# A change to a kernel

A Trainium2 kernel in raw Bass for eight cores. Each change is traced through the code before it is run; then its result is given, and at the end why.

## The inputs

From the reference program:

~~~python
D_MODEL = 1024
BATCH = 8
SEQ = 2048
DEPTH = 1
DEC_BATCH = 128
DEC_SEQ = 8
PAST_LEN = 16384
CONV_W = 4
LRU_WIDTH = D_MODEL
LRU_BLOCKS = 8
LRU_BLOCK = LRU_WIDTH // LRU_BLOCKS
LRU_C = 8.0
GDN_HEADS = 8
GDN_DK = 128
GDN_DV = 128
GDN_KEY_W = GDN_HEADS * GDN_DK
GDN_VAL_W = GDN_HEADS * GDN_DV
GDN_QKV_W = 2 * GDN_KEY_W + GDN_VAL_W
GDN_CHUNK = 64
NORM_EPS = 1e-6
IN_SPLITS = (LRU_WIDTH, LRU_WIDTH, GDN_QKV_W, GDN_VAL_W, GDN_HEADS, GDN_HEADS, D_MODEL, D_MODEL)
IN_WIDTH = sum(IN_SPLITS)
def setup_inputs(seed: int = 0) -> dict:
    key = jax.random.key(seed)
    ks = jax.random.split(key, 24)
    f32 = jnp.float32
    nrm = lambda k, shape, s: jax.random.normal(k, shape, f32) * s
    a_u = jax.random.uniform(ks[14], (DEPTH, LRU_WIDTH), f32, 0.9, 0.999)
    dt = jnp.exp(jax.random.uniform(ks[17], (DEPTH, GDN_HEADS), f32, np.log(0.001), np.log(0.1)))
    return {
        "x_prompt": nrm(ks[0], (BATCH, SEQ, D_MODEL), 1.0),
        "x_sample": nrm(ks[1], (DEC_BATCH, DEC_SEQ, D_MODEL), 1.0),
        "state_lru_conv": nrm(ks[2], (DEPTH, DEC_BATCH, CONV_W - 1, LRU_WIDTH), 1.0),
        "state_lru_h": nrm(ks[3], (DEPTH, DEC_BATCH, LRU_WIDTH), 0.5),
        "state_gdn_conv": nrm(ks[4], (DEPTH, DEC_BATCH, CONV_W - 1, GDN_QKV_W), 1.0),
        "state_gdn_S": nrm(ks[5], (DEPTH, DEC_BATCH, GDN_HEADS, GDN_DK, GDN_DV), 0.1),
        "norm_pre": 1.0 + nrm(ks[6], (DEPTH, D_MODEL), 0.05),
        "norm_post": 1.0 + nrm(ks[7], (DEPTH, D_MODEL), 0.05),
        "w_in": nrm(ks[8], (DEPTH, D_MODEL, IN_WIDTH), D_MODEL ** -0.5),
        "lru_conv_w": nrm(ks[9], (DEPTH, CONV_W, LRU_WIDTH), CONV_W ** -0.5),
        "lru_conv_b": nrm(ks[10], (DEPTH, LRU_WIDTH), 0.02),
        "lru_wa": nrm(ks[11], (DEPTH, LRU_BLOCKS, LRU_BLOCK, LRU_BLOCK), LRU_BLOCK ** -0.5),
        "lru_ba": nrm(ks[12], (DEPTH, LRU_WIDTH), 0.02),
        "lru_wx": nrm(ks[13], (DEPTH, LRU_BLOCKS, LRU_BLOCK, LRU_BLOCK), LRU_BLOCK ** -0.5),
        "lru_bx": nrm(ks[15], (DEPTH, LRU_WIDTH), 0.02),
        "lru_a_logit": jnp.log(a_u) - jnp.log1p(-a_u),
        "gdn_conv_w": nrm(ks[16], (DEPTH, CONV_W, GDN_QKV_W), CONV_W ** -0.5),
        "gdn_A_log": jnp.log(jax.random.uniform(ks[18], (DEPTH, GDN_HEADS), f32, 1.0, 16.0)),
        "gdn_dt_bias": dt + jnp.log(-jnp.expm1(-dt)),
        "gdn_norm_w": 1.0 + nrm(ks[19], (DEPTH, GDN_DV), 0.05),
        "w_br_lru": nrm(ks[20], (DEPTH, LRU_WIDTH, D_MODEL), LRU_WIDTH ** -0.5),
        "w_br_gdn": nrm(ks[21], (DEPTH, GDN_VAL_W, D_MODEL), GDN_VAL_W ** -0.5),
        "w_out": nrm(ks[22], (DEPTH, D_MODEL, D_MODEL), D_MODEL ** -0.5),
    }
~~~

## The kernel

This version passes the check below. Parts that the changes do not touch are left out, as marked.

~~~python
import numpy as np
import concourse.bass as bass
import concourse.mybir as mybir
from concourse.bass_utils import run_bass_kernel_spmd
from contextlib import ExitStack
F32 = mybir.dt.float32
BF16 = mybir.dt.bfloat16
F32R = mybir.dt.float32r
AF = mybir.ActivationFunctionType
ALU = mybir.AluOpType
NCORES = 8
D = 1024
KC = 8
NT = 17
TT = NT * 128
EPS = 1e-6
NV = 169
V_NPRE, V_LCW, V_LCB, V_LBA, V_LBX, V_LAL, V_GCW, V_GNW = 0, 8, 40, 48, 56, 64, 72, 168
SEGS = [(0, 512), (512, 1024), (1024, 1536), (1536, 2048), (2048, 2176)]
# ... lines 20 to 25 left out
    def up(self, ins, by=1):
        ins.then_inc(self.sem, by)
        self.n += by
        return self.n
class Eng:
    def __init__(self, e, seen):
        self.e = e
        self.seen = seen
    def wait_ge(self, sig, value):
        if value > self.seen.get(sig, 0):
            self.e.wait_ge(sig.sem, sig.base + value)
            self.seen[sig] = value
def levels(k):
    return 7 if k % 5 < 4 else 3
def gdn_order():
    when = []
    def put(t, *task):
        when.append((t, len(when), task))
    starts, burst = [], []
    tp = tc = th = 0.0
    ends = [(0.0, 0.0)] * 3
    for k in range(20):
        full = k % 5 < 4
# ... lines 49 to 55 stand in the diff
        tp += 36.0 * f
        tc = starts[-1][1] + 1.2 * (len(half) - 1) + 2.4 * (2 * levels(k) + 1 if full else 7)
# ... lines 58 to 69 left out
    for k in range(20):
        s = k % 5
        full = s < 4
# ... lines 73 to 108 stand in the diff
            put(t, "tr", k, x)
# ... lines 110 to 169 left out
def lru_order():
    when = []
    def put(t, *task):
        when.append((t, len(when), task))
    at = [23.0 * (i // 5) + 5.2 * (i % 5) for i in range(42)]
    for i in range(40):
        g, s = i // 5, i % 5
        t, t1 = at[i], at[i + 1]
# ... lines 178 to 180 left out
        put(t1 + 1.8, "cv", g, s)
# ... lines 182 to 189 stand in the diff
    for g in range(8):
# ... lines 191 to 195 left out
        for h in range(2):
            put(t + 11.6 + 0.2 * h, "sq", g, h)
            put(t + 12.8 + 2.4 * h, "bm", g, h)
            put(t + 15.0 + 2.8 * h, "sc", g, h)
# ... lines 200 to 207 stand in the diff
        self.nc = bass.Bass("TRN2", target_bir_lowering=False)
        self.st = ExitStack()
        self.nsb = 0
        self.live, self.idle = [], []
        self.seen = {e: {} for e in ("pe", "act", "dve", "pool", "sp")}
    def sig(self, name):
        if self.idle:
            s = Sig(name, *self.idle.pop())
        else:
            s = Sig(name, self.st.enter_context(self.nc.semaphore(name)), 0)
        self.live.append(s)
        return s
    def dsig(self, name):
        return Sig(name, self.st.enter_context(self.nc.semaphore(name)), 0)
    def end_phase(self):
        self.idle += [(s.sem, s.base + s.n) for s in self.live]
        self.live = []
    def sb(self, ph, name, shape, dt=F32):
        self.nsb += 1
        return ph.enter_context(self.nc.sbuf_tensor("s%d_%s" % (self.nsb, name), shape, dt))
    def bank(self, i, a=0, b=512):
        return self.pst[i // 2][:, (i % 2) * 512 + a:(i % 2) * 512 + b]
    def bank16(self, i):
        return self.pst[i // 2][:, (i % 2) * 512:(i % 2) * 512 + 512].bitcast(BF16)
    def xsrc(self, i):
        return self.xp[i * 128:(i + 1) * 128, :] if i < 16 else self.xs
    def ydst(self, i):
        return self.yp[i * 128:(i + 1) * 128, :] if i < 16 else self.ys
    def build(self):
        nc, st = self.nc, self.st
        with st:
            self.io()
            self.pst = [st.enter_context(nc.psum_tensor("ps%d" % i, [128, 1024], F32)) for i in range(4)]
# ... lines 241 to 249 left out
            with ExitStack() as ph:
                self.phase_gdn(ph)
                self.end_phase()
# ... lines 253 to 262 stand in the diff
                self.end_phase()
# ... lines 264 to 273 left out
        self.vecs_d, self.npost_d = i("vecs", [128, NV]), i("npost", [1, D])
        self.alog_d, self.dtb_d = i("alog", [1, 8]), i("dtb", [1, 8])
        self.winr, self.wba_d = i("winr", [64, 128, KC, 128]), i("wba", [128, KC, 16])
        self.wa_d, self.wx_d = i("wa", [128, 8, 128]), i("wx", [128, 8, 128])
        self.wbl_d, self.wbg_d = i("wbl", [8, 128, KC, 128]), i("wbg", [8, 128, KC, 128])
        self.wout_d = i("wout", [128, KC, D])
        self.grow_d = [nc.dram_tensor("grow%d" % a, [48, TT], BF16, kind="Internal").ap() for a in range(2)]
        self.yp, self.ys = o("yp", [2048, D]), o("ys", [128, D])
        self.o_plc, self.o_plh = o("o_plc", [3, D]), o("o_plh", [1, D])
        self.o_pgc, self.o_pgs = o("o_pgc", [3, 3072]), o("o_pgs", [8, 128, 128])
        self.o_slc, self.o_slh = o("o_slc", [48, D]), o("o_slh", [16, D])
        self.o_sgc, self.o_sgs = o("o_sgc", [48, 3072]), o("o_sgs", [16, 8, 128, 128])
    def persistent(self):
        st, sb = self.st, self.sb
        self.vecs = sb(st, "vecs", [128, NV])
        self.idf, self.idb = sb(st, "idf", [128, 128]), sb(st, "idb", [128, 128], BF16)
        self.onesb = sb(st, "onesb", [128, 2], BF16)
        self.ustr, self.ustr_b = sb(st, "ustr", [128, 128]), sb(st, "ustrb", [128, 128])
        self.W = [[sb(st, "w%d_%d" % (j, hh), [128, KC, 128], BF16) for j in range(4)] for hh in range(2)]
        self.w_in = [[self.dsig("w_in%d_%d" % (hh, j)) for j in range(4)] for hh in range(2)]
# ... lines 294 to 296 left out
        self.lcT, self.h0T, self.gcT = sb(st, "lcT", [128, 8, 48]), sb(st, "h0T", [128, 8, 16]), sb(st, "gcT", [128, 24, 51])
        self.xn, self.gdn_out = sb(st, "xn", [128, KC, TT], BF16), sb(st, "gdn_out", [128, KC, TT], BF16)
# ... lines 299 to 301 left out
        self.stg_lc, self.stg_lh = sb(st, "stg_lc", [128, 8, 51]), sb(st, "stg_lh", [128, 8, 17])
    def load_w(self, e, hh, j, src):
        self.w_in[hh][j].up(e.dma_start(out=self.W[hh][j][:], in_=src), 16)
    def early(self, ph):
        sb = self.sb
# ... lines 307 to 311 left out
        nc, sb = self.nc, self.sb
# ... lines 313 to 319 left out
        stp, stc, dv, av = self.sig("state_psum"), self.sig("state_copied"), self.sig("const_dve"), self.sig("const_act")
        with nc.Block() as block:
            @block.sync
            def _(e):
                q = Eng(e, self.seen["sp"])
                loaded.up(e.dma_start(out=self.vecs[:], in_=self.vecs_d), 16)
                loaded.up(e.dma_start(out=alog[:], in_=self.alog_d.broadcast_to([128, 8])), 16)
                loaded.up(e.dma_start(out=self.dtb[:], in_=self.dtb_d.broadcast_to([128, 8])), 16)
                st_in.up(e.dma_start(out=tmp[:, 0:D], in_=self.slc), 16)
                st_in.up(e.dma_start(out=tmp[:, D:D + 3072], in_=self.sgc), 16)
                st_in.up(e.dma_start(out=tmp2[:], in_=self.slh), 16)
                q.wait_ge(loaded, 48)
# ... lines 332 to 361 left out
            def _(e):
                q = Eng(e, self.seen["pe"])
                q.wait_ge(masks, 1)
                blkp.up(e.matmul(self.bank(0, 0, 128), lhsT=selT[:], rhs=selT[:], start=True, stop=True))
                q.wait_ge(st_in, 48)
                for b in range(4):
                    for g in range(8):
                        c = (b * 8 + g) * 128
                        i = e.transpose(out=self.bank(1 + b, g * 48, g * 48 + 48), in_=tmp[:, c:c + 128], identity=self.idf[0:48, 0:48])
                    stp.up(i)
                for g in range(8):
                    i = e.transpose(out=self.bank(5, g * 16, g * 16 + 16), in_=tmp2[:, g * 128:(g + 1) * 128], identity=self.idf[0:16, 0:16])
                stp.up(i)
            @block.vector
            def _(e):
                q = Eng(e, self.seen["dve"])
                q.wait_ge(blkp, 1)
                blks.up(e.tensor_copy(out=blk[:], in_=self.bank(0, 0, 128)))
                q.wait_ge(loaded, 48)
                dv.up(e.tensor_scalar(out=self.hb[:], in0=self.vecs[:, V_LBA:V_LBA + 16], scalar1=0.5, scalar2=None, op0=ALU.mult))
                q.wait_ge(av, 3)
                dv.up(e.tensor_scalar(out=self.hc[:], in0=clru[:], scalar1=-4.0, scalar2=None, op0=ALU.mult))
                dv.up(e.tensor_scalar(out=self.negA[:], in0=alog[:], scalar1=-1.0, scalar2=None, op0=ALU.mult))
                for b in range(4):
                    q.wait_ge(stp, b + 1)
                    dst = self.lcT[:] if b == 0 else self.gcT[:, (b - 1) * 8:b * 8, 3:51]
                    stc.up(e.tensor_copy(out=dst, in_=self.bank(1 + b, 0, 384).rearrange("p (g s) -> p g s", s=48)))
                q.wait_ge(stp, 5)
                stc.up(e.tensor_scalar(out=self.h0T[:], in0=self.bank(5, 0, 128).rearrange("p (g s) -> p g s", s=16), scalar1=2.0, scalar2=None,
                                       op0=ALU.mult))
            @block.scalar
            def _(e):
                q = Eng(e, self.seen["act"])
                q.wait_ge(loaded, 48)
                av.up(e.activation(out=clru[:], in_=self.vecs[:, V_LAL:V_LAL + 8], func=AF.Exp, scale=-1.0))
                q.wait_ge(av, 1)
                av.up(e.activation(out=clru[:], in_=clru[:], func=AF.Ln, bias=1.0))
                q.wait_ge(av, 2)
                av.up(e.activation(out=alog[:], in_=alog[:], func=AF.Exp))
    def phase_a(self, ph):
        nc, sb = self.nc, self.sb
        NB = 4
        xt = [sb(ph, "xt%d" % i, [128, D]) for i in range(NB)]
        x16 = [sb(ph, "x16_%d" % i, [128, D], BF16) for i in range(NB)]
        junk, ss = sb(ph, "junk", [128, D], BF16), sb(ph, "ssA", [128, NT])
# ... lines 407 to 414 left out
        rs, av = self.sig("x_rstd"), self.sig("a_act")
# ... lines 416 to 420 left out
            def _(e):
                q = Eng(e, self.seen["sp"])
                for i in range(NT):
                    q.wait_ge(x16s, i - NB + 1)
                    xin[i % NB].up(e.dma_start(out=xt[i % NB][:], in_=self.xsrc(i)), 16)
                for a in range(2):
                    q.wait_ge(rcp, 3 * a + 3)
                    row_out.up(e.dma_start(out=self.grow_d[a], in_=gst[a][:]), 16)
                q.wait_ge(row_out, 32)
            @block.gpsimd
            def _(e):
                wba_in.up(e.dma_start(out=wba[:], in_=self.wba_d), 16)
                ones6.up(e.memset(g6[0][:, :, :, 0:3], 1.0))
                ones6.up(e.memset(g6[1][:, :, :, 3:6], 1.0))
# ... lines 435 to 534 left out
    def phase_gdn(self, ph):
        nc, sb, sig = self.nc, self.sb, self.sig
        order = gdn_order()
        V = self.vecs
        num, S, units, wides = {}, {}, [], []
        for task in order:
# ... lines 541 to 548 left out
            if nm in ("proj", "conv", "ssum", "dec", "ont"):
                wides.append(task)
        uidx = {u: i for i, u in enumerate(units)}
        wide = {task: i for i, task in enumerate(wides)}
# ... lines 553 to 559 stand in the diff
        zbuf = [sb(ph, "gzb%d" % i, [128, 516], F32R) for i in range(3)]
# ... lines 561 to 567 stand in the diff
        nlam = [sb(ph, "gnl%d" % i, [128, 4, 2]) for i in range(3)]
        kt, vr = ([sb(ph, "g%s%d" % (n, i), [128, 4, 128], BF16) for i in range(2)] for n in ("kt", "vr"))
        gD, gS = ([sb(ph, "g%s%d" % (n, i), [128, 4, 128]) for i in range(2)] for n in ("D", "S"))
        kg = [sb(ph, "gkg%d" % i, [128, 4, 128], BF16) for i in range(2)]
        py = [[sb(ph, "gpy%d_%d" % (j, i), [128, 4, 2, 128], BF16) for j in range(2)] for i in range(2)]
# ... lines 573 to 579 left out
        on, junk = sb(ph, "gon", [128, 4, 128], BF16), sb(ph, "gjk", [128, 2, 128], BF16)
# ... lines 581 to 588 left out
        v_q, v_s32, dv, av, lv_ = sig("gram_q"), sig("s32"), sig("gdn_dve"), sig("gdn_act"), sig("gdn_pool")
        def done(*task):
            return S[task[0]], num[task]
# ... lines 592 to 599 left out
        def ntok(k):
            return SEGS[seg(k)][1] - SEGS[seg(k)][0]
# ... lines 602 to 637 left out
        def wide_read(o):
            if o[0] == "proj":
                return zdone(*o[1:]) if o[3] < 3 else done("silu", *o[1:])
# ... lines 641 to 647 stand in the diff
        def wbank(task):
            return wide[task] % 2
# ... lines 650 to 658 left out
        def zcopy(q, task, copy, count):
# ... lines 660 to 662 left out
            q.wait_ge(*done("proj", k, hh, j))
            q.wait_ge(S["conv"], ci - 2)
# ... lines 665 to 675 left out
        with nc.Block() as block:
# ... lines 677 to 702 left out
            def _(e):
# ... lines 704 to 710 left out
                for task in order:
# ... lines 712 to 726 left out
                    elif nm == "hs":
# ... lines 728 to 730 left out
                        q.wait_ge(*done("zin", k, hh, j))
                        S[nm].up(e.tensor_copy(out=halo[:, hh * 3 + j, 0:3], in_=z[:, 512:515]))
                    elif nm == "sqr":
                        hh, j = task[2:]
                        c = kq[k % 3][:, 0:nb(k) if seg(k) < 4 else 1, hh, 1 - j, :]
                        q.wait_ge(*done("silu", k, hh, j))
                        if k >= 1:
                            q.wait_ge(*done("ssum", k - 1))
                        S[nm].up(e.tensor_tensor(out=v3(sqb[hh][j][:, 0:ntok(k)]), in0=c, in1=c, op=ALU.mult))
# ... lines 740 to 746 stand in the diff
                        S[nm].up(diag(k, hh, j))
                    elif nm == "lam":
                        c, h = ntok(k) // 128, heads(k)
                        q.wait_ge(*done("rs", k))
# ... lines 751 to 756 left out
                    elif nm == "lms":
# ... lines 758 to 760 left out
                        q.wait_ge(*done("lam", k))
                        d = lv_.up(e.tensor_tensor(out=b4(gS[x][:, 0:n, :]), in0=m4(usm, k), in1=bs(lam[k % 3], k, x), op=ALU.mult))
                        q.wait_ge(lv_, d)
                        q.wait_ge(*done("dexp", k, x))
# ... lines 765 to 988 left out
            @block.vector
            def _(e):
# ... lines 991 to 997 stand in the diff
                        q.wait_ge(*done("tr", k, x))
                        q.wait_ge(*done("rs", k))
                        S[nm].up(e.tensor_tensor(out=b4(vr[x][:, 0:n, :]), in0=b4(v3(self.bank16(half(x, 1))[:, 0:n * 128])), in1=bs(ir[k % 2], k, x), op=ALU.mult))
                    elif nm == "qa":
# ... lines 1002 to 1005 left out
                        q.wait_ge(*done("lms", k, x))
# ... lines 1007 to 1107 left out
            def _(e):
                q = Eng(e, self.seen["act"])
                for task in order:
# ... lines 1111 to 1113 left out
                    elif nm == "silu":
# ... lines 1115 to 1117 left out
                        if j == 3:
                            q.wait_ge(*done("proj", k, hh, j))
                            src, dst = self.bank(wbank(("proj", k, hh, j)), 0, n), self.gdn_out[:, heads(k) + hh, c0:c1]
                        else:
                            q.wait_ge(*done("conv", k, hh, j))
                            src = v3(self.bank(wbank(("conv", k, hh, j)), 0, n))
                            if j == 2:
                                if k >= 2:
                                    q.wait_ge(*done("tr", k - 2, 1 if seg(k - 2) < 4 else 0))
                                dst = vf[k % 2][:, 0:c, hh, :]
                            else:
                                if k >= 3:
                                    q.wait_ge(*chain_done(k - 3))
                                dst = kq[k % 3][:, 0:c, hh, 1 - j, :]
                        S[nm].up(e.activation(out=dst, in_=src, func=AF.Silu))
                    elif nm == "dexp":
                        x, n = task[2], nb(k)
                        q.wait_ge(*done("dec", k, x))
# ... lines 1136 to 1151 stand in the diff
                    elif nm == "ktc":
# ... lines 1153 to 1214 left out
    def phase_lru(self, ph):
        nc, sb, sig = self.nc, self.sb, self.sig
        order = lru_order()
        V, W, w_in = self.vecs, self.W, self.w_in
        num, S = {}, {}
# ... lines 1220 to 1227 left out
        xh = [sb(ph, "lxh%d" % i, [128, 512], BF16) for i in range(2)]
        xf = [sb(ph, "lxf%d" % i, [128, 512]) for i in range(2)]
# ... lines 1230 to 1234 left out
        dv, av, lv_, l_dg = sig("lru_dve"), sig("lru_act"), sig("lru_pool"), sig("lru_diag")
        def done(*task):
            return S[task[0]], num[task]
# ... lines 1238 to 1244 left out
        def ntok(s):
            return SEGS[s][1] - SEGS[s][0]
# ... lines 1247 to 1253 left out
        def slot(g, s):
            return num[("x", g, s)] - 1
# ... lines 1256 to 1275 left out
        with nc.Block() as block:
            @block.gpsimd
            def _(e):
# ... lines 1279 to 1283 left out
                for task in order:
                    nm, g, s = task
                    i2 = g % 2
                    if nm == "zi":
# ... lines 1288 to 1292 left out
                        elif s < 4:
                            q.wait_ge(*zc_done(i - 1))
# ... lines 1295 to 1313 stand in the diff
                        if g > 0:
# ... lines 1315 to 1317 left out
                    elif nm == "bm":
# ... lines 1319 to 1321 left out
                        q.wait_ge(*done("b1", g, 1 if h == 0 else 4))
# ... lines 1323 to 1335 left out
            def _(e):
                q = Eng(e, self.seen["pe"])
                for task in order:
# ... lines 1339 to 1350 left out
                    elif nm == "cv":
# ... lines 1352 to 1357 left out
                        for t in range(4):
                            src = z[:, t:t + n] if s < 4 else z3(z)[:, :, t:t + 8]
                            dst = self.bank(4 + i % 2, 0, n) if s < 4 else s8(self.bank(4 + i % 2, 0, n))
                            ins = e.matmul(dst, lhsT=dg[g % 2][:, t, :], rhs=src, start=(t == 0), stop=(t == 3))
                        S[nm].up(ins)
                    elif nm == "ri":
                        i, n = slot(g, s), ntok(s)
                        q.wait_ge(w_in[1][0], 80)
                        q.wait_ge(w_in[1][1], 80)
                        q.wait_ge(*done("xh", g, s))
# ... lines 1368 to 1371 left out
            def _(e):
                q = Eng(e, self.seen["act"])
                for task in order:
                    nm, g, s = task
# ... lines 1376 to 1387 stand in the diff
                        ab_free(q, g, h)
                        av.up(e.activation(out=ab(g, h)[0][:, cols(s)], in_=self.bank(6, 0, n), func=AF.Tanh, scale=0.5, bias=self.hb[:, g:g + 1]))
                        q.wait_ge(S["b1"], i - 1)
# ... lines 1391 to 1407 left out
            def _(e):
                q = Eng(e, self.seen["dve"])
                for task in order:
                    nm, g, s = task
# ... lines 1412 to 1417 stand in the diff
                        q.wait_ge(*done("sl", g, s))
                        S[nm].up(e.scalar_tensor_tensor(out=t, in0=t, scalar=1.0, in1=self.bank(2 + i % 2, 0, n), op0=ALU.add, op1=ALU.mult))
                    elif nm == "b1":
                        i, n, h = slot(g, s), ntok(s), half(s)
                        q.wait_ge(*done("th", g, s))
                        q.wait_ge(*done("xf", g, s))
# ... lines 1424 to 1444 left out
                    elif nm == "ou":
                        h = s
                        w = 1024 + 128 * h
                        q.wait_ge(*done("sc", g, h))
# ... lines 1449 to 1491 stand in the diff
                for u, (c, s) in enumerate(units):
                    w = SEGS[s][1] - SEGS[s][0]
                    q.wait_ge(v_t, 2 * (u - 1))
# ... lines 1495 to 1500 stand in the diff
                for u, (c, s) in enumerate(units):
                    w = SEGS[s][1] - SEGS[s][0]
                    q.wait_ge(l_m, u - 1)
                    for j, (t, o) in enumerate(((s3, t1), (s4, t2))):
                        q.wait_ge(a_t, 2 * u + j + 1)
# ... lines 1506 to 1599 stand in the diff
        _NC_CACHE["nc"] = K().build()
# ... lines 1601 to 1603 left out
def kernel(x_prompt, x_sample, state_lru_conv, state_lru_h, state_gdn_conv, state_gdn_S,
# ... lines 1605 to 1608 left out
    winr = _f(wcat.reshape(KC, 128, 64, 128).transpose(2, 1, 0, 3))
# ... lines 1610 to 1614 left out
    wout = _f(np.asarray(w_out)[0].reshape(KC, 128, D).transpose(1, 0, 2))
# ... lines 1616 to 1648 left out
~~~

## The check

Each version is built for the chip and then run in the instruction-level simulator with its race detector on. The run must end, and the outputs must be finite and agree with the reference within bounds. A version can fail by a data race, a semaphore race, a deadlock, NaN or inf, wrong values, a read of memory that it has not written, or a refusal by the build. The simulator fills memory that was never written with NaN and refuses most reads of bytes that still belong to an earlier tile. The race detector takes semaphore waits and drains, with what follows from them, as order. Queue order serves between TensorE's matmuls and transposes, except in the row-tile case below; on another engine it does not order a compute instruction's write after an earlier compute instruction's read, whatever the distance. It also counts as data races, when nothing orders them, two engines on one PSUM bank and 32-partition quadrant, reads included; two matmuls from different row tiles of one tiling mode into one bank and quadrant; and two Pool instructions in which different Q7 cores both read or both write the same 16 partitions, the cores being counted from each operand's start partition. A wait on an engine's compute instruction covers its earlier compute instructions. Most reads of SBUF or PSUM bytes last written under another tensor's name are refused, padding included.

## Change 1, to the kernel above

~~~diff
--- before.py
+++ after.py
@@ -49,7 +49,7 @@
         half = (0, 1) if full else (0,)
         tp = max(tp, ends[-3][1] - 4.0)
         f = 1.0 if full else 0.55
-        burst.append(tp + 25.3 * f)
+        burst.append(tp + (28.2 if full else 16.2))
         tc = max(tc, tp + 36.0 * f, ends[-2][1] - (8.0 if k % 5 != 1 else 1.0))
         th = max(th, tc + 1.2 * (len(half) - 1) + 2.4 * (2 * levels(k) + 1 if full else 7))
         starts.append((tp, tc, th))
@@ -73,36 +73,40 @@
         f = 1.0 if full else 0.55
         tp, tc, th = starts[k]
         half = (0, 1) if full else (0,)
+        gap, late = (4.3, 2.1) if full else (2.4, 1.2)
         for n, (hh, j) in enumerate(((0, 1), (1, 1), (0, 0), (1, 0), (0, 2), (1, 2))):
-            t = 4.3 * n
-            put(tp + f * t, "proj", k, hh, j)
-            put(tp + f * (t - 1.0), "zin", k, hh, j)
-            put(tp + f * (t + 1.9), "zcd" if j == 0 else "zca", k, hh, j)
+            t = tp + gap * n
+            put(t, "proj", k, hh, j)
+            put(t - 0.6, "zin", k, hh, j)
+            put(t + 1.9 * f, "zcd" if j == 0 else "zca", k, hh, j)
             if s < 3:
-                put(tp + f * (t + 2.6), "hs", k, hh, j)
-            t += 6.4 if n < 5 else 5.4
-            put(tp + f * t, "conv", k, hh, j)
-            put(tp + f * (t + 1.1), "silu", k, hh, j)
+                put(t + 2.6, "hs", k, hh, j)
+            t += gap + (late if n < 5 else 0.0)
+            put(t, "conv", k, hh, j)
+            t += 1.2 if full else 0.6
+            put(t, "silu", k, hh, j)
             if j < 2:
-                put(tp + f * (t + 1.9), "sqr", k, hh, j)
+                put(t + 0.7, "sqr", k, hh, j)
         for hh in range(2):
-            t = 29.0 + 3.5 * hh
-            put(tp + f * t, "proj", k, hh, 3)
-            put(tp + f * (t + 2.0), "silu", k, hh, 3)
+            t = tp + (30.0 + 3.4 * hh if full else 17.4 + 1.2 * hh)
+            put(t, "proj", k, hh, 3)
+            put(t + (2.0 if full else 1.2), "silu", k, hh, 3)
         if s == 4:
             for n, (hh, j) in enumerate(((0, 1), (1, 1), (0, 0), (1, 0), (0, 2), (1, 2), (0, 3), (1, 3))):
-                if k < 19 or (hh, j) not in ((1, 2), (1, 3)):
-                    put(tp + f * (4.3 * n + 3.0 if j < 3 else 34.6 + hh), "wld", k // 5 + 1, hh, j)
+                put(tp + (2.4 * n + 2.0 if j < 3 else 19.5 + hh), "wld", k // 5 + 1, hh, j)
                 if j < 3 and k < 19:
-                    put(tp + f * (4.3 * n + 8.0), "dcv", k // 5 + 1, hh, j)
+                    put(tp + 2.4 * n + 4.6, "dcv", k // 5 + 1, hh, j)
+        t = tp + (24.9 if full else 13.7)
         put(tp, "rows", k)
-        put(tp + f * 24.6, "ssum", k)
-        put(tp + f * 25.5, "rs", k)
-        put(tp + f * 28.0, "lam", k)
+        put(t, "ssum", k)
+        put(t + 0.8, "ssc", k)
+        t = tp + (26.8 if full else 15.4)
         for x in half:
-            put(tp + f * (24.8 + 2.3 * x), "dec", k, x)
-            put(tp + f * (25.3 + 2.6 * x), "dexp", k, x)
-            put(tp + f * (29.0 + 2.6 * x), "lms", k, x)
+            put(t + 0.8 * x, "dec", k, x)
+            put(t + 1.4 + 1.4 * x, "dexp", k, x)
+            put(t + 4.0 + 2.6 * x, "lms", k, x)
+        put(t + 2.1, "rs", k)
+        put(t + 3.2, "lam", k)
         e = 2.4
         for x in half:
             t = tc + 1.2 * x
@@ -182,8 +186,8 @@
         put(t + 2.8 if s < 4 else t + 1.0, "gt", g, s)
         put(t + 4.7 if s < 4 else t + 1.9, "sl", g, s)
         put(t + 5.4 if s < 4 else t + 2.5, "gm", g, s)
-        put(t1 + 3.0, "xf", g, s)
-        put(t1 + 3.7, "xh", g, s)
+        put(t1 + 3.0, "xh", g, s)
+        put(t1 + 3.7, "xf", g, s)
         put(t1 + 4.9, "ri", g, s)
         put(t1 + 5.5, "th", g, s)
         put(t1 + 6.9, "b1", g, s)
@@ -200,8 +204,7 @@
             put(t + 17.5 + 4.1 * h, "ou", g, h)
         if g < 7:
             put(t - 13.0, "dl", g + 1, 0)
-        if g < 6:
-            put(t + 1.2, "wl", g + 2, 0)
+        put(t + 1.2, "wl", g + 2, 0)
     return [task for t, i, task in sorted(when)]
 class K:
     def __init__(self):
@@ -253,10 +256,6 @@
             self.lru_out = self.sb(st, "lru_out", [128, KC, TT], BF16)
             with ExitStack() as ph:
                 self.phase_lru(ph)
-                self.end_phase()
-            self.merged = self.sb(st, "merged", [128, KC, TT], BF16)
-            with ExitStack() as ph:
-                self.phase_merge(ph)
                 self.end_phase()
             with ExitStack() as ph:
                 self.phase_out(ph)
@@ -553,7 +552,8 @@
         reads = [task for task in order if task[0] in ("qc", "sc")]
         convs = [task[1:] for task in wides if task[0] == "conv"]
         W, w_in = self.W, self.w_in
-        lru_w = {(0, 0): self.winr[0], (0, 1): self.winr[1], (0, 2): self.winr[8], (0, 3): self.winr[9], (1, 0): self.wa_d, (1, 1): self.wx_d}
+        later = {(0, 0): self.winr[0], (0, 1): self.winr[1], (0, 2): self.winr[8], (0, 3): self.winr[9], (1, 0): self.wa_d, (1, 1): self.wx_d,
+                 (1, 2): self.winr[48], (1, 3): self.winr[56]}
         dg = [[sb(ph, "gdg%d_%d" % (j, hh), [128, 4, 128], F32R) for j in range(3)] for hh in range(2)]
         kq = [sb(ph, "gkq%d" % i, [128, 4, 2, 2, 128], BF16) for i in range(3)]
         vf = [sb(ph, "gvf%d" % i, [128, 4, 2, 128], BF16) for i in range(2)]
@@ -561,7 +561,8 @@
         halo = sb(ph, "ghalo", [128, 6, 4], F32R)
         sqb = [[sb(ph, "gsq%d_%d" % (hh, j), [128, 512], BF16) for j in range(2)] for hh in range(2)]
         row = [sb(ph, "grow%d" % i, [6, 2, 512], BF16) for i in range(2)]
-        lsum, rr = sb(ph, "glsum", [128, 4, 2]), sb(ph, "grr", [128, 4, 2])
+        sums = sb(ph, "gsum", [128, 16])
+        lsum, rr = (sums[:, 8 * a:8 * a + 8].rearrange("p (c h) -> p c h", h=2) for a in range(2))
         ir = [sb(ph, "gir%d" % i, [128, 4, 2]) for i in range(2)]
         qe = [sb(ph, "gqe%d" % i, [128, 4, 2]) for i in range(4)]
         lam = [sb(ph, "glam%d" % i, [128, 4, 2]) for i in range(3)]
@@ -641,7 +642,7 @@
             if o[0] == "conv":
                 return done("silu", *o[1:])
             if o[0] == "ssum":
-                return done("rs", *o[1:])
+                return done("ssc", *o[1:])
             if o[0] == "dec":
                 return done("dexp", *o[1:])
             return done("go", *o[1:])
@@ -740,7 +741,7 @@
                     elif nm == "wld":
                         hh, j = task[2:]
                         q.wait_ge(*done("proj", 5 * k - 1, hh, j))
-                        self.load_w(e, hh, j, lru_w[(hh, j)] if k == 4 else self.winr[16 + 8 * j + 2 * k + hh])
+                        self.load_w(e, hh, j, later[(hh, j)] if k == 4 else self.winr[16 + 8 * j + 2 * k + hh])
                     elif nm == "dcv":
                         hh, j = task[2:]
                         q.wait_ge(*done("conv", 5 * k - 1, hh, j))
@@ -991,7 +992,13 @@
                 q = Eng(e, self.seen["dve"])
                 for task in order:
                     nm, k = task[0], task[1]
-                    if nm == "zcd":
+                    if nm == "ssc":
+                        n = ntok(k) // 64
+                        q.wait_ge(*done("ssum", k))
+                        q.wait_ge(S["lam"], k)
+                        S[nm].up(e.tensor_copy(out=sums[:].rearrange("p (a n) -> p a n", a=2)[:, :, 0:n],
+                                               in_=self.bank(wbank(("ssum", k)), 0, 16).rearrange("p (a n) -> p a n", a=2)[:, :, 0:n]))
+                    elif nm == "zcd":
                         zcopy(q, task, lambda o, i: e.tensor_copy(out=o, in_=i), dv)
                     elif nm == "vrc":
                         x, n = task[2], nb(k)
@@ -1136,16 +1143,14 @@
                         q.wait_ge(*prior("qa", k, x))
                         S[nm].up(e.activation(out=gD[x][:, 0:n, :], in_=v3(self.bank(wbank(("dec", k, x)), 0, n * 128)), func=AF.Exp))
                     elif nm == "rs":
-                        c, b = ntok(k) // 128, wbank(("ssum", k))
-                        sv = self.bank(b, 0, 16).rearrange("p (a c h) -> p a c h", a=2, h=2)
-                        q.wait_ge(*done("ssum", k))
-                        q.wait_ge(S["lam"], k)
+                        c = ntok(k) // 128
+                        q.wait_ge(*done("ssc", k))
                         if k >= 2:
                             q.wait_ge(*done("vrc", k - 2, 1 if seg(k - 2) < 4 else 0))
                         if k >= 4:
                             q.wait_ge(*done("orr", k - 4, 1 if seg(k - 4) < 4 else 0))
-                        t = av.up(e.activation(out=lsum[:, 0:c, :], in_=sv[:, 0, 0:c, :], func=AF.Ln, bias=EPS))
-                        av.up(e.activation(out=qe[k % 4][:, 0:c, :], in_=sv[:, 1, 0:c, :], func=AF.Identity, scale=128.0 * EPS, bias=128.0 * EPS * EPS))
+                        av.up(e.activation(out=qe[k % 4][:, 0:c, :], in_=rr[:, 0:c, :], func=AF.Identity, scale=128.0 * EPS, bias=128.0 * EPS * EPS))
+                        t = av.up(e.activation(out=lsum[:, 0:c, :], in_=lsum[:, 0:c, :], func=AF.Ln, bias=EPS))
                         q.wait_ge(av, t)
                         av.up(e.activation(out=rr[:, 0:c, :], in_=lsum[:, 0:c, :], func=AF.Exp, scale=-1.0))
                         S[nm].up(e.activation(out=ir[k % 2][:, 0:c, :], in_=lsum[:, 0:c, :], func=AF.Exp, scale=0.5))
@@ -1295,19 +1300,14 @@
                             S[nm].up(e.tensor_copy(out=z[:, 0:3], in_=zb[(i - 1) % 3][:, 512:515]))
                         else:
                             S[nm].up(e.tensor_copy(out=z3(z)[:, :, 0:3], in_=self.lcT[:, g, :].rearrange("p (s i) -> p s i", i=3)))
-                    elif nm == "xh":
-                        i, n = slot(g, s), ntok(s)
-                        q.wait_ge(*done("xf", g, s))
-                        q.wait_ge(S["ri"], i - 1)
-                        S[nm].up(e.tensor_copy(out=xh[i % 2][:, 0:n], in_=xf[i % 2][:, 0:n]))
                     elif nm == "dl":
                         q.wait_ge(S["cv"], num[("cv", g - 2, 4)] if g >= 2 else 0)
                         diag(g)
                     elif nm == "wl":
                         q.wait_ge(*done("x", g - 2, 4))
-                        self.load_w(e, 0, i2, self.winr[g])
+                        self.load_w(e, 0, i2, self.winr[g] if g < 8 else (self.wbl_d[0], self.winr[49])[g - 8])
                         q.wait_ge(*done("gt", g - 2, 4))
-                        self.load_w(e, 0, 2 + i2, self.winr[8 + g])
+                        self.load_w(e, 0, 2 + i2, self.winr[8 + g] if g < 8 else (self.wbg_d[0], self.winr[57])[g - 8])
                     elif nm == "a2":
                         h = s
                         q.wait_ge(*done("ea", g, h))
@@ -1376,12 +1376,11 @@
                     i2 = g % 2
                     if nm == "za":
                         S[nm].up(zcopy(q, g, s, lambda o, i: e.copy(out=o, in_=i), av))
-                    elif nm == "xf":
+                    elif nm == "xh":
                         i, n = slot(g, s), ntok(s)
                         q.wait_ge(*done("cv", g, s))
-                        q.wait_ge(S["xh"], i - 1)
-                        q.wait_ge(S["b1"], i - 1)
-                        S[nm].up(e.activation(out=xf[i % 2][:, 0:n], in_=self.bank(4 + i % 2, 0, n), func=AF.Identity, bias=V[:, V_LCB + g:V_LCB + g + 1]))
+                        q.wait_ge(S["ri"], i - 1)
+                        S[nm].up(e.activation(out=xh[i % 2][:, 0:n], in_=self.bank(4 + i % 2, 0, n), func=AF.Identity, bias=V[:, V_LCB + g:V_LCB + g + 1]))
                     elif nm == "th":
                         i, n, h = slot(g, s), ntok(s), half(s)
                         q.wait_ge(*done("ri", g, s))
@@ -1412,6 +1411,12 @@
                     i2 = g % 2
                     if nm == "zd":
                         S[nm].up(zcopy(q, g, s, lambda o, i: e.tensor_copy(out=o, in_=i), dv))
+                    elif nm == "xf":
+                        i, n = slot(g, s), ntok(s)
+                        q.wait_ge(*done("xh", g, s))
+                        q.wait_ge(S["b1"], i - 1)
+                        S[nm].up(e.tensor_scalar(out=xf[i % 2][:, 0:n], in0=self.bank(4 + i % 2, 0, n), scalar1=V[:, V_LCB + g:V_LCB + g + 1], scalar2=None,
+                                                 op0=ALU.add))
                     elif nm == "gm":
                         i, n, h = num[task] - 1, ntok(s), half(s)
                         t = sg[i2][h][:, cols(s)]
@@ -1449,43 +1454,108 @@
                         q.wait_ge(*done("gm", g, 1 if h == 0 else 4))
                         S[nm].up(e.scalar_tensor_tensor(out=self.lru_out[:, g, 1024 * h:1024 * h + w], in0=mm[h][:], scalar=0.25, in1=sg[i2][h][:],
                                                         op0=ALU.mult, op1=ALU.mult))
-    def phase_merge(self, ph):
+    def phase_out(self, ph):
         nc, sb, sig = self.nc, self.sb, self.sig
-        wm = [[sb(ph, "mw%d_%d" % (i, j), [128, KC, 128], BF16) for j in range(4)] for i in range(2)]
+        NB = 4
+        merged = sb(ph, "merged", [128, KC, TT], BF16)
         s3, s4, t1, t2 = ([sb(ph, "m%s%d" % (n, i), [128, 512]) for i in range(2)] for n in ("s3", "s4", "t1", "t2"))
-        w_in = [[self.dsig("mw_in%d_%d" % (i, j)) for j in range(4)] for i in range(2)]
+        wout, npb = sb(ph, "wout16", [128, KC, D], BF16), sb(ph, "npb", [128, D])
+        ss, junk = sb(ph, "ssD", [128, NT]), t2[1]
+        W, w_in = self.W, self.w_in
+        place = [((1, 2, 4), (1, 3, 4), (0, 0, 8), (0, 2, 8)), ((0, 1, 8), (0, 3, 8), (1, 0, 5), (1, 1, 5))]
+        scr = self.xn[:].rearrange("p k t -> p (k t)").bitcast(F32)
+        yt = [scr[:, i * D:(i + 1) * D] for i in range(NB)]
+        xr = [scr[:, (NB + i) * D:(NB + i + 1) * D] for i in range(NB)]
+        scr2 = self.gdn_out[:].rearrange("p k t -> p (k t)").bitcast(F32)
+        olc, ogc, olh = scr2[0:102, 0:512], scr2[0:102, 512:2048], scr2[0:68, 2048:2304]
         p_m, a_t, v_t, l_m = sig("m_psum"), sig("m_tanh"), sig("m_prod"), sig("merged")
+        wo_in, np_in, xr_in = self.dsig("wout_in"), self.dsig("npost_in"), [self.dsig("xr_in%d" % i) for i in range(NB)]
+        p_st, a_st, st_out = sig("st_psum"), sig("st_rows"), self.dsig("st_out")
+        p_y, a_y, a_ss, v_y, l_y, y_out = sig("y_psum"), sig("y_copied"), sig("y_rstd"), sig("y_scaled"), sig("y_added"), [self.dsig("y_out%d" % i) for i in range(NB)]
+        av, v_last = sig("out_act"), sig("y_last")
         units = [(c, s) for c in range(8) for s in range(5)]
+        NU = len(units)
         src = [self.xn, self.xn, self.lru_out, self.gdn_out]
+        def weights(c, j):
+            hh, i, n = place[c % 2][j]
+            return W[hh][i], w_in[hh][i], 16 * (n + c // 2 + 1)
         with nc.Block() as block:
             @block.gpsimd
             def _(e):
                 q = Eng(e, self.seen["pool"])
-                def load(c):
-                    for j, d in enumerate((self.winr[48 + c], self.winr[56 + c], self.wbl_d[c], self.wbg_d[c])):
-                        w_in[c % 2][j].up(e.dma_start(out=wm[c % 2][j][:], in_=d), 16)
-                load(0)
-                load(1)
+                def load(c, which):
+                    for j in which:
+                        t, s, n = weights(c, j)
+                        s.up(e.dma_start(out=t[:], in_=(self.winr[48 + c], self.winr[56 + c], self.wbl_d[c], self.wbg_d[c])[j]), 16)
+                load(1, (2, 3))
                 for u, (c, s) in enumerate(units):
                     c0, c1 = SEGS[s]
                     if s == 0 and 1 <= c < 7:
                         q.wait_ge(p_m, 4 * u)
-                        load(c + 1)
+                        load(c + 1, range(4))
+                    if (c, s) == (2, 2):
+                        wo_in.up(e.dma_start(out=wout[:], in_=self.wout_d), 16)
                     q.wait_ge(v_t, 2 * u + 2)
-                    l_m.up(e.tensor_tensor(out=self.merged[:, c, c0:c1], in0=t1[u % 2][:, 0:c1 - c0], in1=t2[u % 2][:, 0:c1 - c0], op=ALU.add))
+                    l_m.up(e.tensor_tensor(out=merged[:, c, c0:c1], in0=t1[u % 2][:, 0:c1 - c0], in1=t2[u % 2][:, 0:c1 - c0], op=ALU.add))
+                for i in range(NT - 1):
+                    q.wait_ge(xr_in[i % NB], 16 * (i // NB + 1))
+                    q.wait_ge(v_y, i + 1)
+                    l_y.up(e.tensor_tensor(out=yt[i % NB], in0=yt[i % NB], in1=xr[i % NB], op=ALU.add))
+            @block.sync
+            def _(e):
+                q = Eng(e, self.seen["sp"])
+                def load(i):
+                    xr_in[i % NB].up(e.dma_start(out=xr[i % NB], in_=self.xsrc(i)), 16)
+                np_in.up(e.dma_start(out=npb[:], in_=self.npost_d.broadcast_to([128, D])), 16)
+                q.wait_ge(p_m, 4 * NU - 2)
+                for i in range(NB):
+                    load(i)
+                for i in range(NT):
+                    q.wait_ge(*((l_y, i + 1) if i < NT - 1 else (v_last, 1)))
+                    y_out[i % NB].up(e.dma_start(out=self.ydst(i), in_=yt[i % NB]), 16)
+                    if i + NB < NT:
+                        load(i + NB)
+                for s in y_out:
+                    q.wait_ge(s, s.n)
             @block.tensor
             def _(e):
                 q = Eng(e, self.seen["pe"])
                 for u, (c, s) in enumerate(units):
                     c0, c1 = SEGS[s]
                     for j in range(4):
-                        q.wait_ge(w_in[c % 2][j], 16 * (c // 2 + 1))
+                        t, ws, n = weights(c, j)
+                        q.wait_ge(ws, n)
                         if u >= 2:
                             q.wait_ge(*((a_t, 2 * (u - 2) + j + 1) if j < 2 else (v_t, 2 * (u - 2) + j - 1)))
                         for k in range(KC):
-                            i = e.matmul(self.bank(2 * j + u % 2, 0, c1 - c0), lhsT=wm[c % 2][j][:, k, :], rhs=src[j][:, k, c0:c1],
+                            i = e.matmul(self.bank(2 * j + u % 2, 0, c1 - c0), lhsT=t[:, k, :], rhs=src[j][:, k, c0:c1],
                                          start=(k == 0), stop=(k == KC - 1))
                         p_m.up(i)
+                q.wait_ge(wo_in, 16)
+                q.wait_ge(a_t, 2 * NU)
+                for i in range(NT):
+                    q.wait_ge(l_m, NU - 4 + min(i // 4, 4))
+                    for hf in range(2):
+                        q.wait_ge(a_y, 2 * (i - 2) + hf + 1)
+                        for k in range(KC):
+                            ins = e.matmul(self.bank(2 * (i % 2) + hf), lhsT=merged[:, k, i * 128:(i + 1) * 128], rhs=wout[:, k, hf * 512:(hf + 1) * 512],
+                                           start=(k == 0), stop=(k == KC - 1))
+                        p_y.up(ins)
+                q.wait_ge(v_t, 2 * NU)
+                for b in range(3):
+                    for g in range(4):
+                        t = self.gcT[:, 8 * b + 2 * g:8 * b + 2 * g + 2, :].rearrange("p g s -> p (g s)")
+                        ins = e.transpose(out=self.bank(4 + b)[0:102, g * 128:(g + 1) * 128], in_=t, identity=self.idf[:])
+                    p_st.up(ins)
+                for g in range(4):
+                    t = self.stg_lc[:, 2 * g:2 * g + 2, :].rearrange("p g s -> p (g s)")
+                    ins = e.transpose(out=self.bank(7)[0:102, g * 128:(g + 1) * 128], in_=t, identity=self.idf[:])
+                p_st.up(ins)
+                q.wait_ge(a_st, 1)
+                for g in range(2):
+                    t = self.stg_lh[:, 4 * g:4 * g + 4, :].rearrange("p g s -> p (g s)")
+                    ins = e.transpose(out=self.bank(4)[0:68, g * 128:(g + 1) * 128], in_=t, identity=self.idf[:])
+                p_st.up(ins)
             @block.scalar
             def _(e):
                 q = Eng(e, self.seen["act"])
@@ -1495,6 +1565,44 @@
                     for j, t in enumerate((s3, s4)):
                         q.wait_ge(p_m, 4 * u + j + 1)
                         a_t.up(e.activation(out=t[u % 2][:, 0:w], in_=self.bank(2 * j + u % 2, 0, w), func=AF.Tanh, scale=0.5))
+                q.wait_ge(l_m, NU)
+                for i in range(NT):
+                    t, c = yt[i % NB], ss[:, i:i + 1]
+                    if i >= NB:
+                        q.wait_ge(y_out[i % NB], 16 * (i // NB))
+                    for hf in range(2):
+                        q.wait_ge(p_y, 2 * i + hf + 1)
+                        a_y.up(e.copy(out=t[:, hf * 512:(hf + 1) * 512], in_=self.bank(2 * (i % 2) + hf)))
+                    q.wait_ge(a_y, 2 * i + 2)
+                    q.wait_ge(av, av.n)
+                    av.up(e.activation(out=junk[:].bitcast(BF16), in_=t, func=AF.Square, accum_out=c))
+                    q.wait_ge(av, av.n)
+                    av.up(e.activation(out=c, in_=c, func=AF.Ln, scale=1.0 / D, bias=4.0 * EPS))
+                    q.wait_ge(av, av.n)
+                    a_ss.up(e.activation(out=c, in_=c, func=AF.Exp, scale=-0.5))
+                for b in range(3):
+                    q.wait_ge(p_st, b + 1)
+                    a_st.up(e.copy(out=ogc[:, b * 512:(b + 1) * 512], in_=self.bank(4 + b)[0:102, :]))
+                q.wait_ge(p_st, 4)
+                a_st.up(e.copy(out=olc, in_=self.bank(7)[0:102, :]))
+                q.wait_ge(p_st, 5)
+                a_st.up(e.copy(out=olh, in_=self.bank(4)[0:68, 0:256]))
+                q.wait_ge(a_st, 5)
+                for p in range(2):
+                    for out, n in ((self.o_pgc, 0), (self.o_sgc, 3)):
+                        m = 3 if n == 0 else 48
+                        st_out.up(e.dma_start(out=out.rearrange("i (g p c) -> p i g c", p=2, c=128)[p],
+                                              in_=ogc[51 * p + n:51 * p + n + m, :].rearrange("i (g c) -> i g c", c=128)), 16)
+                    for out, n in ((self.o_plc, 0), (self.o_slc, 3)):
+                        m = 3 if n == 0 else 48
+                        st_out.up(e.dma_start(out=out.rearrange("i (g p c) -> p i g c", p=2, c=128)[p],
+                                              in_=olc[51 * p + n:51 * p + n + m, :].rearrange("i (g c) -> i g c", c=128)), 16)
+                for p in range(4):
+                    for out, n in ((self.o_plh, 0), (self.o_slh, 1)):
+                        m = 1 if n == 0 else 16
+                        st_out.up(e.dma_start(out=out.rearrange("i (g p c) -> p i g c", p=4, c=128)[p],
+                                              in_=olh[17 * p + n:17 * p + n + m, :].rearrange("i (g c) -> i g c", c=128)), 16)
+                q.wait_ge(st_out, st_out.n)
             @block.vector
             def _(e):
                 q = Eng(e, self.seen["dve"])
@@ -1506,94 +1614,14 @@
                         q.wait_ge(p_m, 4 * u + j + 3)
                         v_t.up(e.scalar_tensor_tensor(out=o[u % 2][:, 0:w], in0=t[u % 2][:, 0:w], scalar=1.0, in1=self.bank(4 + 2 * j + u % 2, 0, w),
                                                       op0=ALU.add, op1=ALU.mult))
-    def phase_out(self, ph):
-        nc, sb, sig = self.nc, self.sb, self.sig
-        NB = 4
-        wout, npb = sb(ph, "wout16", [128, KC, D], BF16), sb(ph, "npb", [128, D])
-        ss, junk = sb(ph, "ssD", [128, NT]), sb(ph, "junkd", [128, D], BF16)
-        scr = self.xn[:].rearrange("p k t -> p (k t)").bitcast(F32)
-        yt = [scr[:, i * D:(i + 1) * D] for i in range(NB)]
-        xr = [scr[:, (NB + i) * D:(NB + i + 1) * D] for i in range(NB)]
-        scr2 = self.gdn_out[:].rearrange("p k t -> p (k t)").bitcast(F32)
-        olc, olh, ogc = scr2[0:51, 0:D], scr2[0:17, D:2 * D], scr2[0:51, 2 * D:2 * D + 3072]
-        w_in, np_in, xr_in = self.dsig("wout_in"), self.dsig("npost_in"), [self.dsig("xr_in%d" % i) for i in range(NB)]
-        p_st, v_st, st_out = sig("st_psum"), sig("st_rows"), self.dsig("st_out")
-        p_y, a_y, a_ss, v_y, l_y, y_out = sig("y_psum"), sig("y_copied"), sig("y_rstd"), sig("y_scaled"), sig("y_added"), [self.dsig("y_out%d" % i) for i in range(NB)]
-        av = sig("out_act")
-        stage = [(self.stg_lc[:, g, :], olc, g, 51) for g in range(8)] + [(self.stg_lh[:, g, :], olh, g, 17) for g in range(8)]
-        stage += [(self.gcT[:, g, :], ogc, g, 51) for g in range(24)]
-        with nc.Block() as block:
-            @block.gpsimd
-            def _(e):
-                q = Eng(e, self.seen["pool"])
-                w_in.up(e.dma_start(out=wout[:], in_=self.wout_d), 16)
-                for i in range(NT):
-                    q.wait_ge(xr_in[i % NB], 16 * (i // NB + 1))
-                    q.wait_ge(v_y, i + 1)
-                    l_y.up(e.tensor_tensor(out=yt[i % NB], in0=yt[i % NB], in1=xr[i % NB], op=ALU.add))
-            @block.sync
-            def _(e):
-                q = Eng(e, self.seen["sp"])
-                def load(i):
-                    xr_in[i % NB].up(e.dma_start(out=xr[i % NB], in_=self.xsrc(i)), 16)
-                np_in.up(e.dma_start(out=npb[:], in_=self.npost_d.broadcast_to([128, D])), 16)
-                for i in range(NB):
-                    load(i)
-                q.wait_ge(v_st, 16)
-                for d, t in ((self.o_plc, olc[0:3, :]), (self.o_slc, olc[3:51, :]), (self.o_plh, olh[0:1, :]), (self.o_slh, olh[1:17, :])):
-                    st_out.up(e.dma_start(out=d, in_=t), 16)
-                q.wait_ge(v_st, 40)
-                st_out.up(e.dma_start(out=self.o_pgc, in_=ogc[0:3, :]), 16)
-                st_out.up(e.dma_start(out=self.o_sgc, in_=ogc[3:51, :]), 16)
-                for i in range(NT):
-                    q.wait_ge(l_y, i + 1)
-                    y_out[i % NB].up(e.dma_start(out=self.ydst(i), in_=yt[i % NB]), 16)
-                    if i + NB < NT:
-                        load(i + NB)
-                q.wait_ge(st_out, 96)
-                for s in y_out:
-                    q.wait_ge(s, s.n)
-            @block.tensor
-            def _(e):
-                q = Eng(e, self.seen["pe"])
-                for j, (src, dst, g, n) in enumerate(stage):
-                    q.wait_ge(v_st, j - 3)
-                    p_st.up(e.transpose(out=self.pst[2 + j % 4 // 2][0:n, (j % 2) * 512:(j % 2) * 512 + 128], in_=src, identity=self.idf[:]))
-                q.wait_ge(w_in, 16)
-                for i in range(NT):
-                    for hf in range(2):
-                        q.wait_ge(a_y, 2 * (i - 2) + hf + 1)
-                        for k in range(KC):
-                            ins = e.matmul(self.bank(2 * (i % 2) + hf), lhsT=self.merged[:, k, i * 128:(i + 1) * 128], rhs=wout[:, k, hf * 512:(hf + 1) * 512],
-                                           start=(k == 0), stop=(k == KC - 1))
-                        p_y.up(ins)
-            @block.scalar
-            def _(e):
-                q = Eng(e, self.seen["act"])
-                for i in range(NT):
-                    t, c = yt[i % NB], ss[:, i:i + 1]
-                    if i >= NB:
-                        q.wait_ge(y_out[i % NB], 16 * (i // NB))
-                    for hf in range(2):
-                        q.wait_ge(p_y, 2 * i + hf + 1)
-                        a_y.up(e.copy(out=t[:, hf * 512:(hf + 1) * 512], in_=self.bank(2 * (i % 2) + hf)))
-                    q.wait_ge(a_y, 2 * i + 2)
-                    q.wait_ge(av, av.n)
-                    av.up(e.activation(out=junk[:], in_=t, func=AF.Square, accum_out=c))
-                    q.wait_ge(av, av.n)
-                    av.up(e.activation(out=c, in_=c, func=AF.Ln, scale=1.0 / D, bias=4.0 * EPS))
-                    q.wait_ge(av, av.n)
-                    a_ss.up(e.activation(out=c, in_=c, func=AF.Exp, scale=-0.5))
-            @block.vector
-            def _(e):
-                q = Eng(e, self.seen["dve"])
-                for j, (src, dst, g, n) in enumerate(stage):
-                    q.wait_ge(p_st, j + 1)
-                    v_st.up(e.tensor_copy(out=dst[:, g * 128:(g + 1) * 128], in_=self.pst[2 + j % 4 // 2][0:n, (j % 2) * 512:(j % 2) * 512 + 128]))
                 q.wait_ge(np_in, 16)
                 for i in range(NT):
                     q.wait_ge(a_ss, i + 1)
                     v_y.up(e.scalar_tensor_tensor(out=yt[i % NB], in0=yt[i % NB], scalar=ss[:, i:i + 1], in1=npb[:], op0=ALU.mult, op1=ALU.mult))
+                i = NT - 1
+                q.wait_ge(xr_in[i % NB], 16 * (i // NB + 1))
+                q.wait_ge(v_y, NT)
+                v_last.up(e.tensor_tensor(out=yt[i % NB], in0=yt[i % NB], in1=xr[i % NB], op=ALU.add))
 _NC_CACHE = {}
 def _program():
     if "nc" not in _NC_CACHE:
~~~

### Trace

1. Hunks in order.
 - `burst` becomes tp+28.2 or tp+16.2.
 - `gdn_order` gets new times, a task `ssc`, and `wld` for (1,2),(1,3) at k=19.
 - `lru_order` swaps `xh` and `xf`; `wl` now runs to g+2=9.
 - `build` loses `phase_merge`.
 - `later` adds winr[48] and winr[56] in W[1][2], W[1][3].
 - `sums` [128,16] replaces the tensors `lsum` and `rr`, which become views.
 - `ssum`'s bank reader becomes `ssc` on VectorE; `rs` now reads SBUF.
 - `xh` moves from Pool to ScalarE, `xf` from ScalarE to VectorE; `wl` takes g=8,9.
 - `phase_out` absorbs the merge, reuses W, packs the state transposes, and issues the state DMAs from ScalarE.

2. Wide order, full segment. conv n=4 is at 17.2+6.4=23.6, ssum 24.9, conv n=5 25.8, dec 26.8 and 27.6, proj(0,3) 30.0, proj(1,3) 33.4. Two banks alternate, so each task needs the read of the one two before it; where no `ont` falls between, dec0 needs ssc (25.7), dec1 needs silu(1,2) (27.0), proj(0,3) needs dexp0 (28.2), proj(1,3) needs dexp1 (29.6). Every reader has an earlier time. sqr n=3 is at 12.9+6.4+1.2+0.7=21.2, before ssum.

 Half segment: conv4 13.2, ssum 13.7, conv5 14.4, dec 15.4, proj 17.4 and 18.6; ssc 14.5, silu5 15.0, dexp 16.8. Also forward.

 Pool there: wld n at 2.4n+2.0 waits for proj n at 2.4n; zin n+1 stands at 2.4n+1.8, before it. dcv n at 2.4n+4.6 waits for conv n (at most 2.4n+3.6). wld(1,3) at 20.5 waits for proj at 18.6. Can Pool block what proj needs? proj(1,3) needs dexp0, which needs `prior("qa")` of an earlier block; the old order met that wait earlier (dec1 at 27.1 needed dexp0), so the move only delays it. The chain offsets in lines 110 to 169 are left out.

3. `ssc`, `rs`, `lam`. `ssc` waits for ssum k and for `S["lam"]` at k, so lam of k-1 is done. lam waits for `rs` of its block, whose signal is the last activation, so ScalarE's reads and writes of both halves are ordered before the new copy. Size: n = ntok//64 = 8 or 2, matching c*2 elements; the [a, n] view puts a=0 in columns 0..7 and a=1 in 8..15, as the two views do.

 Inside `rs`, rr is read into qe, then lsum gets Ln in place, `t` is Ln, and `q.wait_ge(av, t)` stands before rr is overwritten. Does it cover the qe read? A wait on Ln covers the earlier instruction, so yes. Dropping `S["lam"]` from rs loses nothing, because `done("ssc", k)` carries it. VectorE reads PSUM and writes SBUF fp32, which is legal.

4. LRU swap. ScalarE: xh waits for cv and `S["ri"]` at i-1, which covers ri of slot i-2, the last user of xh[i%2]. VectorE: xf waits for `done("xh")`, so the two engines do not meet in bank 4+i%2; the Trainium skill's PSUM page makes simultaneous reads a collision, and this wait excludes it. xf then waits for b1 of slot i-2. The reuse wait in `cv` is left out; the old bank reader was xf alone, and xf is now the last of the two readers, so a wait on xf covers both. ri waits for `done("xh")` and b1 for `done("xf")`, both printed. Times: xh t1+3.0, xf 3.7, ri 4.9, b1 6.9, forward.

5. Weight counts. Do bases 4, 5 and 8 agree with the loads? `ri` waits for w_in[1][0] at 80, that is five loads after GDN, the fifth being wa. W[1][2] now also gets its fifth, winr[48]: c=0 needs 16*(4+0+1)=80. W[0][0] has five, then wl g=2,4,6,8: nine, and c=0, j=2 needs 144; the ninth is wbl_d[0]. W[0][2] likewise with wbg_d[0]. W[0][1] and W[0][3] end with winr[49] and winr[57], which c=1, j=0,1 need at 144. W[1][0] gets `load(1, (2, 3))` as its sixth: 16*(5+0+1)=96.

 Middle: c=2 loads at c=1, s=0 after p_m≥20, the end of c=0's 20 groups; W[1][2] needs 96, six loads. Last: c=7, W[0][1]: 9+3=12 loads, needs 16*(8+3+1)=192. Counts agree.

 Is an old buffer overwritten early? wl 8 waits for x(6,4) and gt(6,4), wl 9 for x(7,4) and gt(7,4). W[1][2]'s load waits for proj(19,1,2). Each increment follows a PE wait on the previous count, so no two loads can meet one wait.

6. Merge to output. PE waits `l_m` at 40-4+min(i//4,4): i=0 needs 36, which is unit 35, (c=7, s=0), so tokens 0..511 of all c are in `merged`; i=4 needs 37, i=16 needs 40. Output banks 0..3 held the tanh sources; `a_t` at 80 frees them. From i=2, `a_y` at 2(i-2)+hf+1 frees them. `wo_in` is waited for. wout is a cast, issued from Pool, as the skill's DMA page requires.

 xn as scratch: xr loads wait for p_m≥158, and unit 39's j=1 is 158, the last xn read. yt is written by ScalarE after l_m≥40. The views are of `xn`, so the tensor name stays. 8192 of 8704 fp32 elements are used.

 `junk` is t2[1], 512 fp32 = 1024 bf16; Pool's last read of it precedes l_m=40, which ScalarE has waited for.

7. Tail. Pool adds i=0..15; VectorE adds i=16 after xr_in[0]≥80 (loads 0,4,8,12,16) and v_y≥17, covering its own write. SP waits v_last for i=16. load(16) follows l_y≥13, after Pool read xr[0]. For i=4, ScalarE waits y_out[0]≥16. No cycle: ScalarE leads, then VectorE, Pool, SP.

8. States. PE waits v_t≥80 before banks 4..7. Bank 4+b gets four [102,128] transposes, groups 8b+2g and +1; partition 51p+s. ScalarE copies [102,512] fully written. Bank 4 is reused for `stg_lh` after a_st≥1, its only reader. Destination columns: (g p c) with p=2 gives group 2G+p, matching; with p=4, 4g+p over 17 rows matches too. olc, ogc and olh occupy elements 0..2303 of gdn_out, whose reads ended at p_m=160, implied by l_m≥40. a_st totals 5 and is waited before the DMAs; 16 DMAs raise st_out to 256, waited in full.

9. Space. xn, gdn_out, lru_out: 104448; W: 16384; other printed persistent tensors about 11.6 KB. Phase: merged 34816, s/t 16384, wout 16384, npb 4096, ss 68 = 71748. The printed sum is near 204200 bytes of about 212,800, leaving roughly 8.6 KB for lines 294 to 296 and 299 to 301, which are left out, so the total cannot be formed. Those names that appear (hb, hc) are small.

10. Weighing. No fault stands. The riskiest new access is the reuse of W across three phases, closed by `q.wait_ge(ws, n)` with matching counts; next is the shared bank of xh and xf, closed by `q.wait_ge(*done("xh", g, s))`. Remaining doubt: SBUF total, cv's unseen wait, and unseen chain times. The forecast is a pass.

Verdict before the run: it passes the check (chance of passing: 82 in 100).

### Result

The version passed the check. It also gave the right result on a Trainium2 chip.

## Why change 1 passed

A near version failed with a semaphore race:

~~~text
SemaphoreRace: DVE (I-20576) increments semaphore 170:km from 64 to 65 and is not ordered after SP (I-18040)'s wait for it >= 62, which can be met by Pool (I-17986) (incremented it to 62) and also by this update: on hardware the wait may pass after either.
~~~

From that version to this one:

~~~diff
--- before.py
+++ after.py
@@ -1473,5 +1473,5 @@
         p_st, a_st, st_out = sig("st_psum"), sig("st_rows"), self.dsig("st_out")
         p_y, a_y, a_ss, v_y, l_y, y_out = sig("y_psum"), sig("y_copied"), sig("y_rstd"), sig("y_scaled"), sig("y_added"), [self.dsig("y_out%d" % i) for i in range(NB)]
-        av = sig("out_act")
+        av, v_last = sig("out_act"), sig("y_last")
         units = [(c, s) for c in range(8) for s in range(5)]
         NU = len(units)
@@ -1512,5 +1512,5 @@
                     load(i)
                 for i in range(NT):
-                    q.wait_ge(l_y, i + 1)
+                    q.wait_ge(*((l_y, i + 1) if i < NT - 1 else (v_last, 1)))
                     y_out[i % NB].up(e.dma_start(out=self.ydst(i), in_=yt[i % NB]), 16)
                     if i + NB < NT:
@@ -1622,5 +1622,5 @@
                 q.wait_ge(xr_in[i % NB], 16 * (i // NB + 1))
                 q.wait_ge(v_y, NT)
-                l_y.up(e.tensor_tensor(out=yt[i % NB], in0=yt[i % NB], in1=xr[i % NB], op=ALU.add))
+                v_last.up(e.tensor_tensor(out=yt[i % NB], in0=yt[i % NB], in1=xr[i % NB], op=ALU.add))
 _NC_CACHE = {}
 def _program():
~~~

The place most open to breakage is the last tile's add. The change moves it from Pool to VectorE, while SP still counts finished tiles to release the output DMAs. What holds is the separate signal: `v_last.up(e.tensor_tensor(...))` on VectorE, and on SP `q.wait_ge(*((l_y, i + 1) if i < NT - 1 else (v_last, 1)))`. So `l_y` is raised by Pool alone, 1 to 16, and `v_last` by VectorE alone.

In the near version VectorE raised `l_y` too. Its add waits for `xr_in[0]` at 80 and `v_y` at 17; SP issues load(16) after its wait for `l_y` 13, so the add is ordered after that wait, but nothing orders it after SP's waits for 14, 15 and 16, or after Pool's 14th, 15th and 16th increments. SP's wait for tile 13, 14 or 15 could then be met by Pool's increment or by VectorE's.

The message fits: a wait for at least 62, Pool's increment to 62, VectorE's from 64 to 65. With a base of 48 these are tile 13's wait (`l_y` 14), Pool's 14th increment, and the 16th-to-17th step. The printed name `km` and that base are likely those of a semaphore recycled through `self.idle`, where `Sig` takes a semaphore and its base. The deciding rule comes from the message: a wait must not be satisfiable by an increment that is ordered neither after it nor after the increments that it counted.

The trace in hindsight. The forecast was right. Step 7 decides it: "SP waits v_last for i=16", with VectorE's add on its own signal; it closed order and cycles without naming the mixed-increment risk. Step 10 ranks W reuse and bank 4+i%2 as riskiest instead.

The bank times that step 2 lists hold. Its aside "dec1 at 27.1 needed dexp0" does not fit the half segment that it is weighing there: `half = (0, 1) if full else (0,)` gives that segment no dec1.

Step 9 left the SBUF total open and steps 2 and 4 rested on left-out chain times and `cv`'s wait; the pass settles these for the simulator, and the chip run gave the right result.

To carry over. When one of a loop's producers moves to another engine, check that every semaphore a consumer waits on at intermediate counts is still raised in a fixed order; give the moved instruction its own signal if nothing orders it after those waits or after the increments that they counted.
